# A change to a kernel

A Trainium2 kernel in raw Bass. Each change is traced through the code before it is run; then its result is given, and at the end why.

## The inputs

From the reference program:

~~~python
D_MODEL = 1024
BATCH = 1
SEQ = 256
DEPTH = 2
CHUNK = 64
QBLK = 128
A_HEADS = 4
A_DQK = 64
A_DV = 2 * A_DQK
B_HEADS = 4
B_DH = 128
C_HEADS = 4
C_DK = 128
C_DV = 256
ROPE_BASE = 10000.0
N_BRANCH = 3
D_FF = 2816
CONV_W = 3
LN_EPS = 1e-5
ALPHA = (2 * DEPTH) ** 0.25
BETA = (8 * DEPTH) ** -0.25
SPLITS = (A_HEADS * 2 * A_DQK, A_HEADS * 2 * A_DQK, A_HEADS * A_DV,
          B_HEADS * B_DH, B_HEADS * B_DH, B_HEADS * B_DH, B_HEADS,
          C_HEADS * C_DK, C_HEADS * C_DK, C_HEADS * C_DV, C_HEADS * C_DV,
          N_BRANCH * D_MODEL)
D_IN = int(sum(SPLITS))
SPLIT_IDX = tuple(int(v) for v in np.cumsum(SPLITS)[:-1])
N_MIXERS = 2
N_EVEN = (DEPTH + 1) // 2
N_ODD = DEPTH // 2
ALPHA_2 = (2.0 * DEPTH) ** 0.25
BETA_INIT = (8.0 * DEPTH) ** -0.25
GDN_K_HEADS = 4
GDN_V_HEADS = 8
GDN_HEAD_K = 128
GDN_HEAD_V = 128
GDN_KDIM = GDN_K_HEADS * GDN_HEAD_K
GDN_VDIM = GDN_V_HEADS * GDN_HEAD_V
GDN_CONV = 4
GDN_CHUNK = 64
GDN_QKV = 2 * GDN_KDIM + GDN_VDIM
def setup_inputs(seed=0):
    out = dict(first_inputs(seed))
    for name, value in second_inputs(seed + 1).items():
        if name != "x":
            out[name + "_2"] = value
    return out
def setup_inputs(seed=0):
    import zlib
    import numpy as np
    out = dict(_drawn_inputs(seed))
    spreads = {}
    factors = {'b_in': 4.112,
     'lam_q1': 43.81,
     'lam_k1': 5.207,
     'lam_q2': 8.0,
     'lam_k2': 5.32,
     'g_diff': 8.0,
     'g_ret': 8.0,
     'b_conv': 8.0,
     'a_norm_w_2': 18.332,
     'b_b_in_2': 5.057,
     'b_sinks_2': 8.0,
     'rel_bias_2': 3.052}
    for name, (base, spread) in spreads.items():
        noise = np.random.default_rng([zlib.crc32(name.encode()), seed]).standard_normal(out[name].shape)
        drawn = base * np.exp(spread * noise) if base else spread * noise
        out[name] = __import__('jax').numpy.asarray(drawn.astype(out[name].dtype))
    for name, factor in factors.items():
        out[name] = (out[name] * factor).astype(out[name].dtype)
    return out
~~~

## The kernel

This version passes the check below. Parts that the changes do not touch are left out, as marked.

~~~python
from contextlib import ExitStack
import math
import numpy as np
import concourse.bass as bass
from concourse import mybir
ALU = mybir.AluOpType
ACT = mybir.ActivationFunctionType
F32 = mybir.dt.float32
F32R = mybir.dt.float32r
AX = mybir.AxisListType.X
P = 128
S = 256
NT = S // P
D = 1024
KD = D // P
# ... lines 16 to 23 left out
GK, GV, GD = 4, 8, 128
# ... lines 25 to 211 left out
        self.order, self.count = order, count
# ... lines 213 to 221 left out
        slot, before, per = self.place(at, name)
# ... lines 223 to 225 left out
    def full(self, at, name):
        slot, before, per = self.place(at, name)
        v = at.value(per, before + 1)
        return self.filled[slot], v * self.unit
# ... lines 230 to 234 left out
    def vacated(self, at, name):
        slot, before, per = self.place(at, name)
        return self.freed[slot], at.value(per, before + 2)
# ... lines 238 to 248 left out
    def vacated(self, e, j):
        return self.freed[j % E_SLOTS], e * (E_LOADS // E_SLOTS) + (j // E_SLOTS + 2)
    def fills(self, j):
        return self.filled[j % E_SLOTS], 16
    def full(self, e, j):
        return self.filled[j % E_SLOTS], (e * (E_LOADS // E_SLOTS) + (j // E_SLOTS + 1)) * 16
# ... lines 255 to 260 left out
        self.n, self.at = 0, None
    def count(self):
        self.n += 1
        return self.n
    def enter(self, part, turn=None):
        self.at, self.n = Pass(part, turn), 0
def program(nc, ins, out):
    ctx = ExitStack()
    with ctx:
# ... lines 270 to 293 left out
        hT = sb("hT", [P, KD, S])
# ... lines 295 to 310 left out
        def view(at, *dims, of=None):
            n = int(np.prod(dims))
            v = (arena if of is None else of)[:, at:at + n]
            if len(dims) == 1:
                return v
            names = "abc"[:len(dims)]
            return v.rearrange("p (" + " ".join(names) + ") -> p " + " ".join(names),
                               **dict(zip(names, dims)))
        def both(high, low, *dims):
            return view(high, *dims, of=arena_parts), view(low, *dims, of=arena_parts)
        ident, ones = const("ident"), const("ones")
        steps, causal, blocks = const("steps"), const("causal"), const("blocks")
        upto = steps[:, P:2 * P]
        levels = const("levels").rearrange("p (n i) -> p n i", n=LEVELS)
        decay = const("decay").rearrange("p (h i) -> p h i", h=C_HEADS)
        cos = const("cos").rearrange("p (t f) -> p t f", t=NT)
        sin = const("sin").rearrange("p (t f) -> p t f", t=NT)
        below = const("below").rearrange("p (a b) -> p a b", a=NE)
        mod = view(0, 4, 512)
        forget = view(2048, NT, B_HEADS, S)
        zA = view(4096, NT, 1536)
        zB = view(7168, NT, 1544)
        zCqk = view(10256, NT, 1024)
        zCv = view(12304, NT, 1024)
        zCg = view(14352, NT, 1024)
        aT = view(16400, 8, S)
        bT = view(18448, 8, S)
        cT = view(20496, 8, S)
        forget_neg = view(20496, NT, B_HEADS, P)
        gA, gB, gC = h, view(16400, NT, 1024), zA[:, :, 512:1536]
        yA, yB, yC = zA[:, :, 0:512], zB[:, :, 0:512], zCqk
        ada_slots = view(18448, 2, HALF)
        hTs = hT_high, hT_low
        yATs = hT_high[:, 0:4, :], hT_low[:, 0:4, :]
        yBTs = hT_high[:, 4:8, :], hT_low[:, 4:8, :]
        yCTs = both(18448, 20496, KD, S)
        mix, mixTs = zCv, both(14352, 2048, KD, S)
        hid1 = both(4096, 9728, FF1 // P, S)
        gT = view(0, 16, S)
        gq, gk = gT[:, 0:4, :], gT[:, 4:8, :]
        gz = view(4096, NT, 1024)
        gvb = view(6144, NT, GV, P)
        gkn = view(8192, NT, GK, P)
        go = view(9216, NT, 1024)
        gsq = view(9216, 8, S)
        eights = "p (a i) -> p a i"
        gdec = view(11264, GV, P), view(20480, GV, P)
# ... lines 358 to 364 stand in the diff
        gst = view(19456, GV, P)
        gplus, gminus, gpair = gbT, gu, gt
        goTs = both(0, 2048, KD, S)
        hid2 = both(0, 15872, FF2 // P, S)
        relw = view(5632, WQ_HEADS, 384)
        wbias = view(11776, WQ_HEADS, S)
        relspread = h[:, :, :].rearrange("p t (a i) -> p (t a) i", i=P)
        wq = view(0, NT, 1024)
        wkv = view(2048, NT, 256)
        wkd = view(2560, NT, 256)
        wqT = view(3072, 8, S)
        wkT = view(5120, 2, S)
        wo = view(15872, NT, 1024)
        woTs = both(0, 3072, KD, S)
        hidTs = both(0, 3584, FFE // P, P)
        select = view(7168, NT, P, of=arena_parts)
        weigh = view(7424, NT, P)
        weighT = view(7680, NT, P)
        chosenTs = both(8192, 9216, KD, P)
        chosen_out = probsT[:, :, :, :].rearrange("p a b i -> p a (b i)")
        hid_tok = scores[:, 0, :, :]
        xins = [m[:, :, :].rearrange("p (t a) s -> p t (a s)", t=NT) for m in (hT_high, hT_low)]
        nmax = small[:, 0:4].rearrange("p (b m) -> p b m", b=2)
        rsum = small[:, 4:8].rearrange("p (b m) -> p b m", b=2)
        lam = small[:, 8:12]
        stats = small[:, 12:36].rearrange("p (a s) -> p a s", a=4)
        meanvar = small[:, 36:52].rearrange("p (a s) -> p a s", a=8)
        inv = small[:, 52:60]
        logf = small[:, 60:76]
        beta = small[:, 76:92]
        decays = small[:, 92:108]
        cums = small[:, 108:140]
        egc = small[:, 140:156]
        egl = small[:, 156:172]
        tmp = small[:, 172:204]
        esink = small[:, 204:208].rearrange("p (b m) -> p b m", b=2)
        route = sb("route", [P, 2, NT, NE + 1])
        gates, places = route[:, 0, :, 0:NE], route[:, 1, :, 0:NE]
        now = small[:, 208:212].rearrange("p (a t) -> p a t", a=2)
# ... lines 404 to 408 left out
        nw = acted[:, 0, 0:P]
# ... lines 410 to 448 left out
        psum = Banks(BANKS, [sem(f"product_done{i}") for i in range(BANKS)],
                    [sem(f"bank_freed{i}") for i in range(BANKS)], 1, {p: [] for p, _ in PASSES}, JOBS)
        consts_in, x_in, c_in = sem("consts_in"), sem("x_in"), sem("c_in")
        out_written, bias_out, bias_in = sem("out_written"), sem("bias_out"), sem("bias_in")
        pe_step, act_done, dve_done = sem("pe_step"), sem("act_done"), sem("dve_done")
# ... lines 454 to 488 left out
        def _(sp):
# ... lines 490 to 497 left out
            def row_source(at, name, turn):
# ... lines 499 to 505 left out
                return src.to_broadcast([P, 512])
# ... lines 507 to 589 left out
        def _(pe):
# ... lines 591 to 593 left out
            def hand_back():
                while used:
                    w, job = used.pop()
                    pe.wait_ge(*psum.full(at, job))
                    pe.nop().then_inc(*weights.frees(at, w))
# ... lines 599 to 604 left out
            def chunk(name, w, src, kt, width, after=None):
                halves = (kt * width + HALF - 1) // HALF
                each = kt // halves
                for half in range(halves):
# ... lines 609 to 617 left out
                    for t in range(NT):
# ... lines 619 to 621 left out
                        for k in range(each):
# ... lines 623 to 627 left out
                            if k == 0:
                                hand_back()
# ... lines 630 to 640 left out
            def transposes(name, src, tiles, signal, first, waits_each=1, halves_each=0):
                hand_back()
# ... lines 643 to 652 left out
            def up(tiles):
                for j in range(tiles):
# ... lines 655 to 659 left out
                    for g in range(2):
                        for k in range(KD):
# ... lines 662 to 665 left out
                            if k == 0:
                                hand_back()
                    last.then_inc(*psum.fills(at, ("up", j)))
                    used.append((("up", j, 0), ("up", j)))
            def down(hid, tiles):
# ... lines 671 to 675 left out
                for c in range(tiles // 2):
                    w = ("down", c, 0)
                    parts_ = [v.rearrange("p (k n) -> p k n", k=2) for v in split_weights(w)]
                    for i in range(2):
# ... lines 680 to 682 left out
                        for j, (_, t, n) in enumerate(jobs):
# ... lines 684 to 686 left out
                            hand_back()
# ... lines 688 to 693 left out
                    else:
                        used.append((w, jobs[-1]))
                        hand_back()
# ... lines 697 to 725 left out
            def attend_T(kind, h_, t, u, maps):
                hand_back()
# ... lines 728 to 748 left out
            with pe.Fori(0, DEPTH) as l:
                at = Pass("layer", l)
                transposes("hT", x, KD, h_ready, 1, 0)
                for c in range(4):
                    ada_column(c)
                for n in range(6):
                    kind, c = ("A", n) if n < 3 else ("B", n - 3)
                    run(chunk((kind, c), (kind, c), hTs, KD, 512, 0 if n == 0 else None))
                    if n:
                        hand_back()
# ... lines 759 to 769 left out
                next(bg)
                hand_back()
# ... lines 772 to 774 left out
                for h_ in range(A_HEADS):
                    for t in range(NT):
                        attend("A", h_, t, aT[:, h_, :], aT[:, 4 + h_, :], 2)
                        next(bg)
# ... lines 779 to 783 left out
                next(bg)
                hand_back()
# ... lines 786 to 790 left out
                for h_ in range(B_HEADS):
                    for t in range(NT):
                        attend("B", h_, t, bT[:, h_, :], bT[:, 4 + h_, :], 1)
                        next(bg)
# ... lines 795 to 802 left out
                next(bg)
                pe.wait_ge(*qkT_ready.nth(at, 12))
                for h_ in range(C_HEADS):
# ... lines 806 to 811 left out
                    next(bg)
                    hand_back()
# ... lines 814 to 844 left out
            def qkv(i):
# ... lines 846 to 850 left out
                for g in range(2):
                    for k in range(KD):
# ... lines 853 to 856 left out
                        if k == 0:
                            hand_back()
# ... lines 859 to 884 left out
            for n, i in enumerate(QKV):
                qkv(i)
                if n in (2, 4, 5, 6, 7):
                    hand_back()
# ... lines 889 to 904 left out
                    for t in range(NT):
                        four(("kn", t), gk[:, :, toks[t]])
                if n == 6:
                    cum_log(1)
                    for t in range(NT):
                        pe.wait_ge(*psum.vacated(at, ("kn", t)))
                        four(("kT", t), gkn[:, t, :, :])
            for t in range(NT):
                pe.wait_ge(*psum.vacated(at, ("kT", t)))
                heads(("kk", t), lambda i: gk[:, i, toks[t]], lambda i: gk[:, i, toks[t]])
                heads(("qk", t), lambda i: gk[:, i, toks[t]], lambda i: gq[:, i, toks[t]])
            def decay_T(t):
                for q in range(2):
                    pe.wait_ge(*g_exp.nth(at, 2 * t + q + 1))
                    four(("DT", t, q), gdec[t][:, fours[q], :])
            def pair_T(t):
                for q in range(2):
                    pe.wait_ge(*g_pair.nth(at, 2 * t + q + 1))
                    four(("AT", t, q), gpair[t][:, fours[q], :])
            def mask_U(t, lv):
                pe.wait_ge(*g_mask.nth(at, 2 * lv + t + 1))
                for q in range(2):
                    if lv > 1:
                        pe.wait_ge(*psum.vacated(at, ("V", t, lv - 1, q)))
                    elif lv:
                        pe.wait_ge(*psum.vacated(at, ("U", t, 0, q)))
                    heads(("U", t, lv, q), lambda i: gbT[t][:, 4 * q + i, :],
                          lambda i: gt[t][:, 4 * q + i, :] if lv else ident)
            def tokens_v(t):
                pe.wait_ge(*g_silu.nth(at, 8))
                for q in range(2):
                    four(("vn", t, q), gT[:, 8 + 4 * q:12 + 4 * q, toks[t]])
            def zs():
                for c in range(2):
                    yield from chunk(("z", c), ("z", c), hTs, KD, 512)
            zg = zs()
            decay_T(0)
            next(zg)
# ... lines 943 to 954 stand in the diff
                for t in range(NT):
                    if lv == 1:
                        pe.wait_ge(*g_first.nth(at, t + 1))
                    for q in range(2):
                        pe.wait_ge(*psum.vacated(at, ("U", t, lv, q)))
                        if lv > 1:
                            pe.wait_ge(*psum.vacated(at, ("VT", t, lv - 1, q)))
# ... lines 962 to 969 stand in the diff
                heads(("vnew", 0, q), lambda i: gtT[0][:, 4 * q + i, :], lambda i: gvb[:, 0, 4 * q + i, :])
            pe.wait_ge(*g_kd.nth(at, 2))
# ... lines 972 to 977 stand in the diff
            for q in range(2):
                heads(("ob", 0, q), lambda i: gaq[0][:, 4 * q + i, :], lambda i: gvn[0][:, 4 * q + i, :])
            for q in range(2):
                pe.wait_ge(*psum.vacated(at, ("st", q)))
                heads(("oa", q), lambda i: gq[:, (4 * q + i) // 2, toks[1]], lambda i: gst[:, 4 * q + i, :])
            for q in range(2):
                pe.wait_ge(*psum.vacated(at, ("vn", 1, q)))
                pe.wait_ge(*psum.vacated(at, ("wT", q)))
                pe.wait_ge(*psum.vacant(at, ("vnew", 1, q)))
                bank = banks[psum.slot(at, ("vnew", 1, q))]
                for i in range(4):
                    hh = 4 * q + i
# ... lines 990 to 995 stand in the diff
                heads(("ob", 1, q), lambda i: gaq[1][:, 4 * q + i, :], lambda i: gvn[1][:, 4 * q + i, :])
            transposes("goT", go, KD, y_ready, 1, 1, 1)
            for n in range(2):
                run(chunk(("gout", n), ("gout", n), goTs, KD, 512, None if n else 4))
            transposes("fxT", x, KD, h_ready, 2, 0, 1)
            pe.wait_ge(*group_split.nth(at, 12))
            up(FF2 // P)
            hand_back()
            pe.wait_ge(*rel_spread.nth(at, 1))
            pe.wait_ge(*rows.full(at, ("hot", 0)))
            hot = rows.slot(at, ("hot", 0))
            for h_ in range(WQ_HEADS):
                pe.wait_ge(*psum.vacant(at, ("rel", h_)))
                bank = banks[psum.slot(at, ("rel", h_))]
                mm(bank[:, 0:384], relspread[0:BUCKETS, h_, :], R[0:BUCKETS, hot, 0:384],
                   start=True, stop=True).then_inc(*psum.fills(at, ("rel", h_)))
            down(hid2, FF2 // P)
            transposes("wxT", x, KD, h_ready, 4, 0, 1)
            for c in range(2):
                run(chunk(("wq", c), ("wq", c), hTs, KD, 512, None if c else 12))
            run(chunk(("wkv", 0), ("wkv", 0), hTs, KD, 256))
            hand_back()
            pe.wait_ge(*zB_ready.nth(at, 1))
            transposes("wqT", wq, 8, None, 0)
            transposes("wkT", wkd, 2, None, 0)
            pe.wait_ge(*qkT_ready.nth(at, 6))
            u = 0
            def window_out(u):
                ph, pt = divmod(u, NT)
                g = ph // 4
                attend_out("W", ph, pt, u, lambda m, kt: wkv[:, kt, 128 + g * 64:192 + g * 64], 2)
            for hp in range(WQ_HEADS // 2):
                for t in range(NT):
                    attend("W", hp, t, wqT[:, hp, :], wkT[:, hp // 4, :], 2)
                    if u:
                        attend_T("W", (u - 1) // NT, (u - 1) % NT, u - 1, 2)
                    if u > 1:
                        window_out(u - 2)
# ... lines 1034 to 1042 left out
            hand_back()
# ... lines 1044 to 1160 left out
        def _(act):
# ... lines 1162 to 1177 left out
            def high(n):
                for _ in range(n):
                    w = next(state["split"])
                    act.wait_ge(*high_vacant(a.at, w))
                    act.wait_ge(*weights.full(a.at, w))
                    width = W_WIDTH.get(w[0], HALF)
                    for cols in (slice(0, width // 2), slice(width // 2, width)):
                        do(high_slot(a.at, w)[:, cols], raw(a.at, w)[:, cols],
                           ACT.Copy).then_inc(main_highs.filled[main_highs.slot(a.at, w)], 1)
            def high_tiles(name, n, dst, shift=None):
                if shift is not None:
                    act.wait_ge(*mod_ready.nth(a.at, 1 + shift // 16))
                for q in range(n):
                    for t in range(NT):
# ... lines 1192 to 1201 left out
                        for i in range(4):
                            f = 4 * q + i
                            o = do(hT[:, f, cols], bank[:, i * P:(i + 1) * P], ACT.Identity,
# ... lines 1205 to 1207 left out
                        do(d, hT[:, 4 * q:4 * q + 4, cols], ACT.Copy).then_inc(*group_high.event(a.at))
# ... lines 1209 to 1238 left out
            def hidden(n, func, conv):
                for j in range(n):
                    act.wait_ge(*psum.full(a.at, ("up", j)))
                    bank = banks[psum.slot(a.at, ("up", j))]
                    high(1)
# ... lines 1244 to 1255 left out
            with act.Fori(0, DEPTH) as l:
                a.enter("layer", l)
                state["var"], state["split"] = 0, iter(SPLIT["layer"])
                high(2)
                high_tiles("hT", 2, hTs, shift=0)
# ... lines 1261 to 1263 left out
                high(8)
                tiles("aT", 2, aT, qkT_ready)
                high(4)
                high(2)
                for u in range(8):
                    exps(u, u % NT, 2)
                    evict_probsT("A", u // NT, u % NT, u, 1)
                    high(1)
# ... lines 1272 to 1279 left out
                high(1)
                for u in range(8, 16):
                    exps(u, u % NT, 1)
                    evict_probsT("B", (u - 8) // NT, u % NT, u, 1)
                    high(1)
# ... lines 1285 to 1287 left out
                high(1)
# ... lines 1289 to 1291 left out
                for n, g in enumerate((gA, gB, gC)):
# ... lines 1293 to 1295 left out
                    high(2 if n < 2 else 1)
# ... lines 1297 to 1299 left out
                high(2)
                high_tiles("yC", 2, yCTs)
                high(6)
                high_tiles("mT", 2, mixTs)
                high(4)
# ... lines 1305 to 1307 left out
                high(9)
                root(2)
                assert next(state["split"], None) is None
# ... lines 1311 to 1315 left out
            high(2)
            high_tiles("gxT", 2, hTs)
            high(1)
# ... lines 1319 to 1337 left out
            for n, p in enumerate(QKV):
# ... lines 1339 to 1344 left out
                high(1)
# ... lines 1346 to 1349 left out
                    do(beta, beta, ACT.Sigmoid)
                    do(tmp[:, 0:16], tmp[:, 0:16], ACT.Exp)
                    do(cums[:, 0:8], cums[:, 0:8], ACT.Exp).then_inc(*g_gated.event(a.at))
                if n == 2:
                    act.wait_ge(*g_gate.nth(a.at, 2))
                    do(tmp[:, 0:16], tmp[:, 0:16], ACT.Ln).then_inc(*g_gated.event(a.at))
                if n == 5:
                    act.wait_ge(*g_gate.nth(a.at, 3))
                    do(egc, cums[:, 0:16], ACT.Exp)
                    do(egl, egl, ACT.Exp).then_inc(*g_gated.event(a.at))
                    decay(0)
                if n == 6:
                    act.wait_ge(*g_gate.nth(a.at, 4))
                    do(norms, norms, ACT.Sqrt).then_inc(*g_gated.event(a.at))
            for t in range(NT):
                carry(("kT", t), gk[:, :, t * P:(t + 1) * P])
            silu(7)
            decay(1)
            for t in range(NT):
                act.wait_ge(*psum.full(a.at, ("qk", t)))
                bank = banks[psum.slot(a.at, ("qk", t))]
                do(gaq[t].rearrange("p (a b) i -> p a b i", b=2),
                   bank[:, :].rearrange("p (a i) -> p a i", a=4).unsqueeze(2).to_broadcast([P, 4, 2, P]),
                   ACT.Copy).then_inc(*psum.frees(a.at, ("qk", t)))
            def z_in(c):
                for t in range(NT):
                    act.wait_ge(*psum.full(a.at, ("z", c, t)))
                    bank = banks[psum.slot(a.at, ("z", c, t))]
                    do(gz[:, t, c * 512:(c + 1) * 512], bank[:, :], ACT.Silu).then_inc(*psum.frees(a.at, ("z", c, t)))
            def scaled_v(t):
                for q in range(2):
                    act.wait_ge(*psum.full(a.at, ("vn", t, q)))
                    bank = banks[psum.slot(a.at, ("vn", t, q))]
                    for i in range(4):
                        hh = 4 * q + i
                        o = do(gvb[:, t, hh, :], bank[:, i * P:(i + 1) * P], ACT.Copy,
                               scale=beta[:, 8 * t + hh:8 * t + hh + 1])
                    o.then_inc(*psum.frees(a.at, ("vn", t, q)))
            for q in range(2):
# ... lines 1389 to 1412 stand in the diff
            high_tiles("goT", 2, goTs)
            high(4)
            root(2)
            high_tiles("fxT", 2, hTs)
            hidden(FF2 // P, ACT.Silu, False)
            high(11)
            root(2)
            high_tiles("wxT", 2, hTs)
            high(5)
            tiles("wqT", 2, wqT, qkT_ready)
            tiles("wkT", 1, wkT, qkT_ready, width=2)
            for u in range(16):
                exps(u, u % NT, 2, sink=True)
                if u:
                    evict_probsT("W", (u - 1) // NT, (u - 1) % NT, u - 1, 2)
            evict_probsT("W", 7, 1, 15, 2)
            high_tiles("woT", 2, woTs)
            high(3)
            for j in range(RAISED - 1):
                raise_slot(0, j)
            root(2)
            high_tiles("mxT", 2, hTs)
            raise_slot(0, RAISED - 1)
            assert next(state["split"], None) is None
            act.wait_ge(*route_pre.nth(a.at, 1))
            do(tmp[:, 0:16], tmp[:, 0:16], ACT.Exp).then_inc(*route_exp.event(a.at))
            act.wait_ge(*route_exp.last(a.at))
            def high_part(job, d):
                act.wait_ge(*psum.full(a.at, job))
                bank = banks[psum.slot(a.at, job)]
                n = d.shape[1]
                do(d, bank[:, 0:n * P].rearrange("p (a i) -> p a i", a=n), ACT.Copy
                   ).then_inc(*group_high.event(a.at))
                act.wait_ge(*group_high.last(a.at))
            def gathered():
                for q in range(2):
                    high_part(("chosen", q), chosenTs[0][:, 4 * q:4 * q + 4, :])
            gathered()
            act.nop().then_inc(act_done, 1)
            act.wait_ge(act_done, a.count())
            act.sem_clear(act_done)
            def expert(e, first, upto, gather_next):
# ... lines 1455 to 1464 left out
                for j in range(first, RAISED):
                    raise_slot(e, next(todo))
                for c in range(n):
                    raise_slot(e, next(todo))
                    raise_slot(e, next(todo))
# ... lines 1470 to 1478 left out
                raise_slot(e, next(todo))
# ... lines 1480 to 1502 left out
        def _(dve):
# ... lines 1504 to 1515 left out
            def low(n):
                for _ in range(n):
                    w = next(state["split"])
                    width = W_WIDTH.get(w[0], HALF)
                    for n, cols in enumerate((slice(0, width // 2), slice(width // 2, width))):
                        dve.wait_ge(*main_highs.part(v.at, w, n + 1))
                        tt(lows(v.at, w)[:, cols], raw(v.at, w)[:, cols],
                           high_slot(v.at, w)[:, cols].bitcast(F32), ALU.subtract
                           ).then_inc(*low_ready.event(v.at))
# ... lines 1525 to 1528 left out
            def low_tiles(name, n, dst, shifted=False):
                for q in range(n):
                    for t in range(NT):
# ... lines 1532 to 1536 left out
                        if shifted:
                            tt(dst[1][:, f, cols], hT[:, f, cols], hi, ALU.subtract
# ... lines 1539 to 1602 left out
            def layernorm(name):
# ... lines 1604 to 1615 left out
                for n in range(2):
# ... lines 1617 to 1621 left out
                    tt(half, half, g.unsqueeze(1).to_broadcast([P, NT, 512]), ALU.mult).then_inc(dve_done, 1)
                    dve.wait_ge(dve_done, v.count())
                    tt(half, half, b.unsqueeze(1).to_broadcast([P, NT, 512]), ALU.add).then_inc(dve_done, 1)
# ... lines 1625 to 1658 left out
            def hidden(n, hid):
                for j in range(n):
                    low(1)
                    finish_hidden(j, hid, False)
            def hidden_conv(n, hid, taps):
                for j in range(n):
# ... lines 1665 to 1667 left out
                    low(1)
# ... lines 1669 to 1707 left out
            with dve.Fori(0, DEPTH) as l:
# ... lines 1709 to 1723 left out
                low(2)
                low_tiles("hT", 2, hTs, shifted=True)
# ... lines 1726 to 1749 left out
                for n in range(6):
                    kind, c = ("A", n) if n < 3 else ("B", n - 3)
                    z, ready = (zA, zA_ready) if n < 3 else (zB, zB_ready)
                    low(1)
                    ada(4 + n, 0)
                    low(1)
# ... lines 1756 to 1764 left out
                low(2)
# ... lines 1766 to 1813 left out
                def spread_forget():
                    for t in range(NT):
                        V.tensor_copy(forget[:, t, :, :], f3[:, t, :].unsqueeze(2).to_broadcast([P, B_HEADS, S])).then_inc(dve_done, 1)
                        dve.wait_ge(dve_done, v.count())
                    for t in range(NT):
                        i = ts(forget_neg[:, t, :, :], f3[:, t, :].unsqueeze(2).to_broadcast([P, B_HEADS, P]),
# ... lines 1820 to 1826 left out
                for u in range(8):
# ... lines 1828 to 1840 left out
                    if u % 2 == 0:
                        next(bg)
                    if u:
                        a_out(u - 1)
                    low(1)
# ... lines 1846 to 1849 left out
                next(bg)
                a_out(7)
                low(1)
# ... lines 1853 to 1862 left out
                def scale_a():
# ... lines 1864 to 1866 left out
                    for t in range(NT):
                        ya = yA[:, t, :].rearrange("p (h f) -> p h f", h=A_HEADS)
                        tt(ya, ya, invs[:, 4 * t:4 * t + 4].unsqueeze(2).to_broadcast([P, A_HEADS, P]), ALU.mult).then_inc(dve_done, 1)
# ... lines 1870 to 1873 left out
                def rotate(t):
                    for s in range(2):
# ... lines 1876 to 1878 left out
                        cs = cos[:, t, :].unsqueeze(1).to_broadcast([P, C_HEADS, 64])
                        sn = sin[:, t, :].unsqueeze(1).to_broadcast([P, C_HEADS, 64])
# ... lines 1881 to 1892 left out
                for u in range(8, 16):
# ... lines 1894 to 1899 left out
                    if u % 2:
                        next(bg)
                    if u > 8:
                        b_out(u - 1)
                    low(1)
# ... lines 1905 to 1912 left out
                low(1)
                for h_ in range(C_HEADS):
# ... lines 1915 to 1923 left out
                    if h_ % 2 == 0:
                        next(bg)
                    low(1)
# ... lines 1927 to 1936 left out
                next(bg)
                low(1)
# ... lines 1939 to 1950 left out
                for t in range(NT):
# ... lines 1952 to 1962 left out
                    low(1)
                dve.nop().then_inc(*rows.frees(v.at, ("gret", 0)))
                dve.nop().then_inc(*rows.frees(v.at, ("gret", 1)))
                for b_, g in enumerate((gA, gB, gC)):
# ... lines 1967 to 1983 left out
                    low(2 if b_ < 2 else 0)
                dve.nop().then_inc(*h_ready.event(v.at))
                low(2)
                low_tiles("mT", 2, mixTs)
                low(2)
                residual(outs("out")[0:2], 0, ALPHA)
                low(2)
# ... lines 1991 to 1997 left out
                low(2)
                ada(10, 0)
                low(1)
                ada(10, 1)
                low(2)
                ada_in(10)
                ada(11, 0)
                low(1)
                ada(11, 1)
                low(3)
# ... lines 2008 to 2010 left out
                assert next(state["split"], None) is None
# ... lines 2012 to 2017 left out
            low(2)
# ... lines 2019 to 2030 left out
            V.tensor_copy(nw, par[:, 16:144]).then_inc(*rows.frees(v.at, ("gpar", 0)))
# ... lines 2032 to 2034 left out
            low(1)
            def spread8(col):
                return col.unsqueeze(2).to_broadcast([P, GV, P])
            def pairs8(t):
                return gkn[:, t, :, :].unsqueeze(2).to_broadcast([P, GK, 2, P])
# ... lines 2040 to 2044 left out
            eye = ident.unsqueeze(1).to_broadcast([P, GV, P])
# ... lines 2046 to 2048 left out
            def mask_decays(t):
                for q in range(2):
                    dve.wait_ge(*psum.full(v.at, ("G", t, q)))
                    bank = banks[psum.slot(v.at, ("G", t, q))]
                    tt(gdec[t][:, halves[q], :], bank[:, :].rearrange("p (a i) -> p a i", a=4),
                       causal[:, P:2 * P].unsqueeze(1).to_broadcast([P, 4, P]), ALU.add
# ... lines 2055 to 2057 left out
            for n, p in enumerate(QKV):
# ... lines 2059 to 2072 left out
                if n not in (1, 2):
                    low(1)
                if n == 1:
                    dve.wait_ge(*g_gated.nth(v.at, 1))
                    ts(t16, t16, 1.0, None, ALU.add).then_inc(*g_gate.event(v.at))
                    low(1)
                if n == 2:
# ... lines 2080 to 2082 left out
                    stt(d16, d16, -1.0, cums[:, 0:8].unsqueeze(1).to_broadcast([P, NT, GV]), ALU.mult, ALU.mult
                        ).then_inc(*g_decays.event(v.at))
                    dve.wait_ge(*g_decays.last(v.at))
                    low(1)
# ... lines 2087 to 2104 left out
                if n == 6:
# ... lines 2106 to 2108 left out
                    for t in range(NT):
                        dve.wait_ge(*psum.full(v.at, ("kn", t)))
                        bank = banks[psum.slot(v.at, ("kn", t))]
                        tt(gkn[:, t, :, :], bank[:, :].rearrange("p (a i) -> p a i", a=4),
                           norms[:, 4 * t:4 * t + 4].unsqueeze(2).to_broadcast([P, 4, P]), ALU.mult
# ... lines 2114 to 2118 left out
                bank = banks[psum.slot(v.at, ("kk", t))]
                for q in range(2):
                    dve.wait_ge(*g_exp.nth(v.at, 2 * t + q + 1))
                    for i in range(4):
                        hh = 4 * q + i
                        o = stt(gpair[t][:, hh, :], bank[:, hh // 2 * P:(hh // 2 + 1) * P], b16[:, t, hh:hh + 1],
                                gdec[t][:, hh, :], ALU.mult, ALU.mult)
                    o.then_inc(*g_pair.event(v.at))
                dve.wait_ge(*g_pair.last(v.at))
                dve.nop().then_inc(*psum.frees(v.at, ("kk", t)))
            def query_key(t):
                dve.wait_ge(*psum.vacated(v.at, ("qk", t)))
                for q in range(2):
                    dve.wait_ge(*psum.full(v.at, ("DT", t, q)))
                    bank = banks[psum.slot(v.at, ("DT", t, q))]
                    g = gaq[t][:, halves[q], :]
                    tt(g, g, bank[:, :].rearrange("p (a i) -> p a i", a=4), ALU.mult
                       ).then_inc(*psum.frees(v.at, ("DT", t, q)))
            def mask_pair(t, lv):
                if lv:
                    dve.wait_ge(*psum.full(v.at, ("U", t, lv - 1, 1)))
                else:
                    for q in range(2):
                        dve.wait_ge(*psum.vacated(v.at, ("AT", t, q)))
                tt(gbT[t], gaT[t], levels[:, lv, :].unsqueeze(1).to_broadcast([P, GV, P]), ALU.mult
                   ).then_inc(*g_mask.event(v.at))
            def first_T(t):
                dve.wait_ge(*g_mask.nth(v.at, t + 1))
                tt(gtT[t], eye, gbT[t], ALU.subtract).then_inc(*g_first.event(v.at))
            def first(t):
                for q in range(2):
                    dve.wait_ge(*psum.full(v.at, ("U", t, 0, q)))
                    bank = banks[psum.slot(v.at, ("U", t, 0, q))]
                    tt(gt[t][:, halves[q], :], ident.unsqueeze(1).to_broadcast([P, 4, P]),
                       bank[:, :].rearrange("p (a i) -> p a i", a=4), ALU.subtract
                       ).then_inc(*psum.frees(v.at, ("U", t, 0, q)))
            def update(name, m, t, lv, q):
                job = (name, t, lv, q)
                dve.wait_ge(*psum.full(v.at, job))
# ... lines 2158 to 2163 stand in the diff
            pair(1)
            mask_pair(0, 0)
            query_key(1)
            mask_pair(1, 0)
            first_T(0)
            first(0)
# ... lines 2170 to 2177 stand in the diff
            for lv in range(1, LEVELS):
                if lv < LEVELS - 1:
                    for t in range(NT):
                        mask_pair(t, lv + 1)
                for t in range(NT):
                    for q in range(2):
                        if lv > 1:
                            dve.wait_ge(*psum.vacated(v.at, ("VT", t, lv - 1, q)))
                        if lv < LEVELS - 1:
                            update("V", gt, t, lv, q)
                        update("VT", gtT, t, lv, q)
                if lv == 1:
                    tt(split8(gdec[0]), pairs8(0), split8(spread8(l16[:, 0, :])), ALU.mult).then_inc(*g_kd.event(v.at))
                    tt(cums[:, 0:8], e16[:, 1, :], b16[:, 1, :], ALU.mult).then_inc(dve_done, 1)
                    dve.wait_ge(dve_done, v.count())
                if lv == 2:
                    tt(split8(gdec[1]), pairs8(1), split8(spread8(cums[:, 0:8])), ALU.mult).then_inc(*g_kd.event(v.at))
                    ts(qscale.rearrange("p (a b) -> p a b", b=2), norms[:, 8:16].unsqueeze(2).to_broadcast([P, 8, 2]),
# ... lines 2196 to 2209 stand in the diff
                    dve.wait_ge(*psum.full(v.at, job))
                    bank = banks[psum.slot(v.at, job)]
                    V.tensor_copy(gvn[t][:, halves[q], :], bank[:, :].rearrange("p (a i) -> p a i", a=4)
                                  ).then_inc(*psum.frees(v.at, job))
            sq = gu[0].rearrange("p a i -> p (a i)")
            def square(t):
                tt(sq, go[:, t, :], go[:, t, :], ALU.mult).then_inc(dve_done, 1)
                dve.wait_ge(dve_done, v.count())
                var = tmp[:, 8 * t:8 * t + 8]
                V.reduce_sum(var, gu[0], axis=AX).then_inc(dve_done, 1)
                dve.wait_ge(dve_done, v.count())
                stt(var, var, 1.0 / P, qsquare[:, 8 * t:8 * t + 8], ALU.mult, ALU.mult).then_inc(dve_done, 1)
                dve.wait_ge(dve_done, v.count())
                ts(var, var, GDN_EPS, None, ALU.add).then_inc(*g_var.event(v.at))
            def normalise(t):
                var = tmp[:, 8 * t:8 * t + 8]
                dve.wait_ge(*g_std.nth(v.at, t + 1))
                V.reciprocal(var, var).then_inc(dve_done, 1)
                dve.wait_ge(dve_done, v.count())
                tt(var, var, qscale[:, 8 * t:8 * t + 8], ALU.mult).then_inc(dve_done, 1)
                dve.wait_ge(dve_done, v.count())
                for q in range(2):
                    o3 = go[:, t, q * 512:(q + 1) * 512].rearrange("p (h f) -> p h f", h=4)
                    tt(o3, o3, tmp[:, 8 * t + 4 * q:8 * t + 4 * q + 4].unsqueeze(2).to_broadcast([P, 4, P]),
                       ALU.mult).then_inc(dve_done, 1)
                    dve.wait_ge(dve_done, v.count())
                    i = tt(go[:, t, q * 512:(q + 1) * 512], go[:, t, q * 512:(q + 1) * 512],
                           gz[:, t, q * 512:(q + 1) * 512], ALU.mult)
                    if t or q:
                        i.then_inc(*y_ready.event(v.at))
            new_v(0)
            for q in range(2):
                dve.wait_ge(*psum.full(v.at, ("oa", q)))
                bank = banks[psum.slot(v.at, ("oa", q))]
                tt(go[:, 1, q * 512:(q + 1) * 512].rearrange("p (a i) -> p a i", a=4),
                   bank[:, :].rearrange("p (a i) -> p a i", a=4),
                   e16[:, 1, 4 * q:4 * q + 4].unsqueeze(2).to_broadcast([P, 4, P]), ALU.mult
                   ).then_inc(*psum.frees(v.at, ("oa", q)))
            for q in range(2):
# ... lines 2249 to 2254 stand in the diff
                dve.wait_ge(*psum.full(v.at, ("ob", 1, q)))
                bank = banks[psum.slot(v.at, ("ob", 1, q))]
                cols = go[:, 1, q * 512:(q + 1) * 512]
                tt(cols, cols, bank[:, :], ALU.add).then_inc(*psum.frees(v.at, ("ob", 1, q)))
# ... lines 2259 to 2264 stand in the diff
            residual(outs("gout")[0:2], None, ALPHA)
            low(2)
            residual(outs("gout")[2:4], None, ALPHA)
            layernorm("ln1")
            low_tiles("fxT", 2, hTs)
            dve.wait_ge(*rows.full(v.at, ("relb", 0)))
            r = R[:, rows.slot(v.at, ("relb", 0)), :]
            V.tensor_copy(relspread[0:BUCKETS, :, :], r[0:BUCKETS, 0:WQ_HEADS].unsqueeze(2)
                                       .to_broadcast([BUCKETS, WQ_HEADS, P])).then_inc(*rel_spread.event(v.at))
            dve.wait_ge(*rel_spread.last(v.at))
            dve.nop().then_inc(*rows.frees(v.at, ("relb", 0)))
            hidden(FF2 // P, hid2)
            dve.wait_ge(*rows.full(v.at, ("tmask", 0)))
            r = R[:, rows.slot(v.at, ("tmask", 0)), :]
            for h_ in range(WQ_HEADS):
                add_row(("rel", h_), r, relw[:, h_, :], width=384)
            dve.nop().then_inc(*bias_made.event(v.at))
            dve.nop().then_inc(*rows.frees(v.at, ("tmask", 0)))
            dve.nop().then_inc(*rows.frees(v.at, ("hot", 0)))
            low(11)
            residual(DOWN, None, ALPHA)
            layernorm("ln2")
            low_tiles("wxT", 2, hTs)
            for c in range(2):
                low(2 - c)
                chunk_in("wq", c, lambda t: wq[:, t, c * 512:(c + 1) * 512])
            low(2)
            dve.wait_ge(*rows.full(v.at, ("wkv", 0)))
            r = R[:, rows.slot(v.at, ("wkv", 0)), :]
            for t in range(NT):
                add_row(("wkv", 0, t), r, wkv[:, t, :], width=256)
            dve.nop().then_inc(*rows.frees(v.at, ("wkv", 0)))
            for t in range(NT):
                i = V.tensor_copy(wkd[:, t, :].rearrange("p (g d f) -> p g d f", g=2, d=2),
                                  wkv[:, t, 0:128].rearrange("p (g f) -> p g f", g=2).unsqueeze(2)
                                  .to_broadcast([P, 2, 2, WD]))
                if t == 0:
                    i.then_inc(dve_done, 1)
# ... lines 2303 to 2309 left out
            def w_out(u):
# ... lines 2311 to 2313 left out
                tt(wo[:, t, hp * P:(hp + 1) * P].rearrange("p (m f) -> p m f", m=2),
                          bank[:, 0:P].rearrange("p (m f) -> p m f", m=2),
                          rinv[:, u % 3, :].unsqueeze(2).to_broadcast([P, 2, WD]), ALU.mult).then_inc(*psum.frees(v.at, ("Wo", hp, t)))
# ... lines 2317 to 2334 left out
            low(2)
            lower_slot(0, 0)
            residual(outs("wout")[0:2], None, ALPHA)
            low(1)
# ... lines 2339 to 2343 left out
            assert next(state["split"], None) is None
# ... lines 2345 to 2353 left out
            tt(tm, lg, nmax[:, 0, :].unsqueeze(2).to_broadcast([P, NT, NE]), ALU.subtract).then_inc(dve_done, 1)
# ... lines 2355 to 2357 left out
            for t in range(NT):
                other = lg[:, t, :].unsqueeze(1).to_broadcast([P, NE, NE])
                own = lg[:, t, :].unsqueeze(2).to_broadcast([P, NE, NE])
# ... lines 2361 to 2379 left out
            tt(gates, gates, nmax[:, 0, :].unsqueeze(2).to_broadcast([P, NT, NE]), ALU.mult).then_inc(dve_done, 1)
# ... lines 2381 to 2384 left out
            V.tensor_copy(work[:, 0:3 * NE], bank[:, 0:3 * NE]).then_inc(*psum.frees(v.at, ("count", 0)))
# ... lines 2386 to 2397 left out
            more_all = more.unsqueeze(1).to_broadcast([P, NE, NE])
# ... lines 2399 to 2404 left out
            tt(hits, number.unsqueeze(1).to_broadcast([P, OVER, NE]),
               index[:, 0:OVER].unsqueeze(2).to_broadcast([P, OVER, NE]), ALU.is_equal).then_inc(dve_done, 1)
            dve.wait_ge(dve_done, v.count())
            tt(hits, hits, more.unsqueeze(1).to_broadcast([P, OVER, NE]), ALU.mult).then_inc(dve_done, 1)
            dve.wait_ge(dve_done, v.count())
            tt(hits, hits, index[:, 0:NE].unsqueeze(1).to_broadcast([P, OVER, NE]), ALU.mult).then_inc(dve_done, 1)
# ... lines 2411 to 2451 left out
            def expert(e, first, upto, own, gather_next, block):
# ... lines 2453 to 2467 left out
                for j in range(first, LOWERED):
                    lower_slot(e, next(todo))
                for c in range(FFE // 256):
                    lower_slot(e, next(todo))
                    lower_slot(e, next(todo))
# ... lines 2473 to 2483 left out
                lower_slot(e, next(todo))
# ... lines 2485 to 2548 left out
    at = 0
# ... lines 2550 to 2554 left out
def pack(i):
# ... lines 2556 to 2558 left out
    for l in range(DEPTH):
# ... lines 2560 to 2579 left out
        slots = [ada[2 * name[1] + name[2]] if name[0] == "ada" else next(slots) for name in W_LOADS["layer"]]
# ... lines 2581 to 2636 left out
~~~

## The check

Each version is built for the chip and then run in the instruction-level simulator with its race detector on. The run must end, and the outputs must be finite and agree with the reference within bounds. A version can fail by a data race, a semaphore race, a deadlock, NaN or inf, wrong values, a read of memory that it has not written, or a refusal by the build. The simulator fills memory that was never written with NaN and refuses most reads of bytes that still belong to an earlier tile.

## Change 1, to the kernel above

~~~diff
--- before.py
+++ after.py
@@ -358,7 +358,7 @@
         gaT = view(12288, GV, P), view(21504, GV, P)
         gbT = view(13312, GV, P), h[:, 0, :].rearrange(eights, i=P)
         gt = view(14336, GV, P), work[:, :].rearrange(eights, i=P)
-        gtT = view(15360, GV, P), hT[:, 0:4, :].rearrange("p a (b i) -> p (a b) i", i=P)
+        gtT = view(15360, GV, P), view(2048, GV, P)
         gu = view(16384, GV, P), h[:, 1, :].rearrange(eights, i=P)
         gaq = view(17408, GV, P), scores[:, :, :, :].rearrange("p a b (c i) -> p (a b c) i", i=P)
         gvn = view(18432, GV, P), probsT[:, :, :, :].rearrange("p a b i -> p (a b) i")
@@ -943,12 +943,12 @@
             pair_T(0)
             decay_T(1)
             next(zg)
+            hand_back()
+            tokens_v(0)
             pair_T(1)
             mask_U(0, 0)
-            next(zg)
+            tokens_v(1)
             mask_U(1, 0)
-            next(zg)
-            hand_back()
             for lv in range(1, LEVELS):
                 for t in range(NT):
                     mask_U(t, lv)
@@ -962,8 +962,6 @@
                         if lv < LEVELS - 1:
                             heads(("V", t, lv, q), lambda i: gtT[t][:, 4 * q + i, :], lambda i: gu[t][:, 4 * q + i, :])
                         heads(("VT", t, lv, q), lambda i: gu[t][:, 4 * q + i, :], lambda i: gtT[t][:, 4 * q + i, :])
-                if lv < 3:
-                    tokens_v(lv - 1)
             for q in range(2):
                 pe.wait_ge(*psum.vacated(at, ("vn", 0, q)))
                 pe.wait_ge(*psum.vacated(at, ("VT", 0, LEVELS - 1, q)))
@@ -972,6 +970,7 @@
             for q in range(2):
                 pe.wait_ge(*psum.vacated(at, ("VT", 1, LEVELS - 1, q)))
                 heads(("wT", q), lambda i: gdec[1][:, 4 * q + i, :], lambda i: gtT[1][:, 4 * q + i, :])
+            next(zg)
             for q in range(2):
                 pe.wait_ge(*psum.vacated(at, ("vnew", 0, q)))
                 heads(("st", q), lambda i: gdec[0][:, 4 * q + i, :], lambda i: gvn[0][:, 4 * q + i, :])
@@ -990,6 +989,8 @@
                     mm(bank[:, i * P:(i + 1) * P], gtT[1][:, hh, :], gvb[:, 1, hh, :], start=True, stop=False)
                     last = mm(bank[:, i * P:(i + 1) * P], gaT[1][:, hh, :], gst[:, hh, :], start=False, stop=True)
                 last.then_inc(*psum.fills(at, ("vnew", 1, q)))
+            next(zg)
+            hand_back()
             for q in range(2):
                 pe.wait_ge(*psum.vacated(at, ("DT", 1, q)))
                 pe.wait_ge(*psum.vacated(at, ("vnew", 1, q)))
@@ -1389,24 +1390,24 @@
                 carry(("AT", 0, q), gaT[0][:, halves[q], :])
             high(1)
             z_in(0)
+            high(1)
+            scaled_v(0)
             for q in range(2):
                 carry(("AT", 1, q), gaT[1][:, halves[q], :])
-            high(1)
-            z_in(1)
+            scaled_v(1)
             for lv in range(1, LEVELS):
                 for t in range(NT):
                     for q in range(2):
                         carry(("U", t, lv, q), gu[t][:, halves[q], :])
-                if lv < 3:
-                    scaled_v(lv - 1)
-                elif lv < 5:
-                    high(1)
             for q in range(2):
                 carry(("wT", q), gaT[1][:, halves[q], :], scale=-1.0)
             for q in range(2):
                 carry(("st", q), gst[:, halves[q], :])
             for q in range(2):
                 carry(("ob", 0, q), go[:, 0, q * 512:(q + 1) * 512].rearrange("p (a i) -> p a i", a=4))
+            high(1)
+            z_in(1)
+            high(1)
             for t in range(NT):
                 act.wait_ge(*g_var.nth(a.at, t + 1))
                 do(tmp[:, 8 * t:8 * t + 8], tmp[:, 8 * t:8 * t + 8], ACT.Sqrt).then_inc(*g_std.event(a.at))
@@ -2158,6 +2159,12 @@
                 bank = banks[psum.slot(v.at, job)]
                 mq = m[t][:, halves[q], :]
                 tt(mq, mq, bank[:, :].rearrange("p (a i) -> p a i", a=4), ALU.subtract).then_inc(*psum.frees(v.at, job))
+            def weigh_z(c):
+                for t in range(NT):
+                    dve.wait_ge(*psum.vacated(v.at, ("z", c, t)))
+                z4 = gz[:, :, c * 512:(c + 1) * 512].rearrange("p t (h f) -> p t h f", h=4)
+                tt(z4, z4, nw.unsqueeze(1).unsqueeze(1).to_broadcast([P, NT, 4, P]), ALU.mult).then_inc(dve_done, 1)
+                dve.wait_ge(dve_done, v.count())
             pair(0)
             query_key(0)
             low(1)
@@ -2170,8 +2177,8 @@
             dve.wait_ge(*g_first.nth(v.at, 1))
             mask_pair(0, 1)
             low(1)
+            dve.wait_ge(*psum.full(v.at, ("vn", 1, 1)))
             first(1)
-            dve.wait_ge(*psum.full(v.at, ("z", 1, 1)))
             first_T(1)
             dve.wait_ge(*g_first.nth(v.at, 2))
             mask_pair(1, 1)
@@ -2196,14 +2203,8 @@
                        GD ** -0.5, None, ALU.mult).then_inc(dve_done, 1)
                     dve.wait_ge(dve_done, v.count())
                     tt(qsquare, qscale, qscale, ALU.mult)
-                if lv in (3, 4):
-                    t = lv - 3
-                    for c in range(2):
-                        dve.wait_ge(*psum.vacated(v.at, ("z", c, t)))
-                    z3 = gz[:, t, :].rearrange("p (h f) -> p h f", h=GV)
-                    tt(z3, z3, nw.unsqueeze(1).to_broadcast([P, GV, P]), ALU.mult).then_inc(dve_done, 1)
-                    dve.wait_ge(dve_done, v.count())
-                    low(1)
+                if lv == 3:
+                    weigh_z(0)
             def new_v(t):
                 for q in range(2):
                     job = ("vnew", t, q)
@@ -2249,6 +2250,8 @@
                 dve.wait_ge(*psum.vacated(v.at, ("ob", 0, q)))
             square(0)
             new_v(1)
+            low(1)
+            weigh_z(1)
             normalise(0)
             for q in range(2):
                 dve.wait_ge(*psum.vacated(v.at, ("oa", q)))
@@ -2259,6 +2262,7 @@
             for q in range(2):
                 dve.wait_ge(*psum.vacated(v.at, ("ob", 1, q)))
             square(1)
+            low(1)
             normalise(1)
             low_tiles("goT", 2, goTs)
             low(2)
~~~

### Trace

Step 1. The diff, in order.
- `gtT[1]` moves from `hT[:, 0:4, :]` to arena columns 2048..3071.
- PE: `hand_back()` and `tokens_v(0)` after the second `next(zg)`, `tokens_v(1)` after `mask_U(0, 0)`. The third and fourth `next(zg)` and the old `hand_back()` leave this place, and `tokens_v(lv - 1)` leaves the level loop.
- PE: the third `next(zg)` lands after the `wT` products, the fourth with `hand_back()` after `("vnew", 1, q)`.
- ACT: `scaled_v` moves forward; `z_in(1)` and two `high(1)` move behind `("ob", 0, q)`.
- DVE: new `weigh_z(c)`; the wait on `("z", 1, 1)` becomes one on `("vn", 1, 1)`, placed before `first(1)`. The weighing at levels 3 and 4 becomes `weigh_z(0)` at level 3 and `weigh_z(1)` after `new_v(1)`. Two `low(1)` move late.

Step 2. New bytes of `gtT[1]`. `gT = view(0, 16, S)` covers 0..4095 and `gT[:, 8:12, :]` is exactly 2048..3071, the transposed v heads of q = 0 for both token tiles. The readers are `four(("vn", t, q), gT[:, 8 + 4 * q:12 + 4 * q, toks[t]])`. The first writer is `first_T(1)`. Can it run before the last reader? DVE now has `dve.wait_ge(*psum.full(v.at, ("vn", 1, 1)))` ahead of it. The Trainium skill's TensorE page says matmuls start and complete in program order, so the increment from the last vn product covers all four vn jobs. The later overlap with `goTs` low at 2048 is written only after the goT transposes, which PE issues behind the last users of `gtT[1]`, wT and `("vnew", 1, q)`. That overlap is ordered too.

Step 3. Moved operands. `z4` has shape [128, 2, 4, 128], three free dimensions, the same count as `pairs8` in a passing `tt`. `nw` [128, 128] with two unsqueezes broadcasts to the same shape, and both are in SBUF. c = 0 covers columns 0..511 of both tiles and c = 1 covers 512..1023, so each element is weighed once. `weigh_z(1)` and its `dve_done` wait precede `normalise(0)`, which reads `gz[:, 0, :]`. Values agree with the old split by t.

Step 4. Weight counts. ACT had 1 + 1 + 2 `high(1)` here and now has 1 + 1 + 1 + 1. DVE had two early `low(1)` and two at levels 3 and 4; now two early, one after `new_v(1)`, one after `square(1)`. The totals stay 4 and 4. Does the second early `high(1)` starve for a slot? If two high slots exist, it needs `("z", 0)` half 1 given back; the added `hand_back()` after the second `next(zg)` does that without any z(1) work. The slot count is in left-out lines.

Step 5. How a z chunk uses PSUM. `halves = (kt * width + HALF - 1) // HALF` and `each = kt // halves`. The value of HALF is not printed, but kt * width = 8 * 512 = 4096, the 256-wide pieces hold 8 * 256 = 2048, and each 512-wide A and B column of the layer pass has two `low(1)`. This gives HALF = 2048, halves = 2, each = 4. A half is thus a split of the contraction, with all 512 columns and both t. Jobs `("z", c, 0)` and `("z", c, 1)` open in half 0 and finish in half 1. Four `next(zg)` match two chunks times two halves. Between a chunk's two nexts, two banks hold unfinished sums.

Step 6. Bank rotation. `psum = Banks(BANKS, ...)` has one filled and one freed semaphore per bank, and `{p: [] ...}` is an empty order per pass. PE is traced before ACT and DVE, so the natural reading is that names are placed in PE's order, round the banks. The body of `place` is left out. A product such as `bank[:, :]` fills 512 fp32, one 2 KiB bank, and the PSUM page gives eight per partition, so BANKS is at most 8.

Step 7. First z chunk under 8 banks, with z(0,0) numbered a: z(0,1) a+1, AT(0) a+2 and a+3, DT(1) a+4 and a+5. The second `next(zg)` then finishes z(0). Next come vn(0) a+6 and a+7, and AT(1,0) at a+8, which needs z(0,0) freed by `z_in(0)`. ACT reaches `z_in(0)` after AT(0) and one `high(1)`, so progress holds. vn(1,0) lands at a+12, the bank of DT(1,0), freed by `query_key(1)`. DVE issues that before its new vn wait, and U(0,0) needs only `mask_pair(0, 0)`. No cycle in this part.

Step 8. Middle trip, level 1. `gvb` is filled by `scaled_v` before the level carries, and PE places U(t, 1, q), V, VT in the old relative order, with no open z bank. These jobs are finished by PE as issued and freed by ACT carries and DVE `update`.

Step 9. Second z chunk, opened by the third `next(zg)` after wT. Number z(1,0) as b:
- z(1,0) b, z(1,1) b+1, both unfinished
- st 0, 1: b+2, b+3
- ob(0) 0, 1: b+4, b+5
- oa 0, 1: b+6, b+7
- vnew(1,0): b+8, which is b modulo 8

Before vnew(1,0), PE executes `pe.wait_ge(*psum.vacant(at, ("vnew", 1, q)))`. That asks for the release of z(1,0), which is `psum.frees(a.at, ("z", c, t))` inside `z_in(1)`. `z_in(1)` first waits on `psum.full(a.at, ("z", 1, 0))`. That fill comes from half 1, in the fourth `next(zg)`, which stands behind both vnew(1, q) on the same PE queue. PE waits for ACT, and ACT waits for a PE instruction behind the blocked wait.

Step 10. Could the count be off by a job, or the fill come in half 0? st, ob(0), oa each loop over q in range(2), giving six jobs plus the two z jobs, eight before vnew(1,0). A fill after half 0 would release a bank with half the contraction, and `z_in` reads each bank once, so the job must end in half 1. With fewer banks the collision comes sooner. In the old order only U(1, 0, 0..1) separated the two halves of z(1), so this wrap never arose.

Step 11. A second hold on ACT: `high(1)` before `z_in(1)` takes the first gout weight. With two high slots it needs z(1) half 0 returned, which happens in the third `next(zg)`. It is not a separate cycle. The DVE `low(1)` after `new_v(1)` sits behind vnew(1) and stops as well.

Step 12. Weighing. The aliasing of `gtT[1]` is closed by the vn wait, and no value fault was found. The bank wrap in step 9 is met on every schedule if banks rotate in order of placement. The remaining doubt is the unseen body of `place`. The forecast is that the run stops with PE at the vacancy wait for `("vnew", 1, 0)` and ACT before or inside `z_in(1)`: a deadlock.

Verdict before the run: it deadlocks (chance of passing: 9 in 100).

### Result

The version deadlocked.

~~~text
DeadlockException: Deadlock detected!
simulate(): machine quiescent with 43 timeline(s) still parked — deadlock:
  core 0 I-1003: parked on SemWait { wait: SyncWait { sync_type: semaphore, id: 104, ant_name: Some("weights_freed0"), wait_mode: sem_ge_imm, wait_value: Some(51), wait_reg: None }, receive_overhead_ns: 0 }
  core 0 I-13407: parked on SemWait { wait: SyncWait { sync_type: semaphore, id: 146, ant_name: Some("product_done6"), wait_mode: sem_ge_imm, wait_value: Some(63), wait_reg: None }, receive_overhead_ns: 8 }
  core 0 I-17767: parked on SemWait { wait: SyncWait { sync_type: semaphore, id: 146, ant_name: Some("product_done6"), wait_mode: sem_ge_imm, wait_value: Some(64), wait_reg: None }, receive_overhead_ns: 7 }
  core 0 I-1972: parked on SemWait { wait: SyncWait { sync_type: semaphore, id: 216, ant_name: Some("bias_made"), wait_mode: sem_ge_imm, wait_value: Some(1), wait_reg: None }, receive_overhead_ns: 8 }
  core 0 I-7232: parked on SemWait { wait: SyncWait { sync_type: semaphore, id: 154, ant_name: Some("bank_freed6"), wait_mode: sem_ge_imm, wait_value: Some(64), wait_reg: None }, receive_overhead_ns: 29 }
[cut]
~~~

## Trying a fix

Step 9 found it. The printed part shows PE at `bank_freed6` 64, ACT's `z_in(1)` likely at `product_done6` 63, DVE's `new_v(1)` likely at 64: z(1,0) and vnew(1,0) share bank 6. The fourth `next(zg)` must precede the vnew(1) waits.

~~~diff
--- before.py
+++ after.py
@@ -980,4 +980,6 @@
                 pe.wait_ge(*psum.vacated(at, ("st", q)))
                 heads(("oa", q), lambda i: gq[:, (4 * q + i) // 2, toks[1]], lambda i: gst[:, 4 * q + i, :])
+            next(zg)
+            hand_back()
             for q in range(2):
                 pe.wait_ge(*psum.vacated(at, ("vn", 1, q)))
@@ -990,6 +992,4 @@
                     last = mm(bank[:, i * P:(i + 1) * P], gaT[1][:, hh, :], gst[:, hh, :], start=False, stop=True)
                 last.then_inc(*psum.fills(at, ("vnew", 1, q)))
-            next(zg)
-            hand_back()
             for q in range(2):
                 pe.wait_ge(*psum.vacated(at, ("DT", 1, q)))
~~~

Both z(1) banks are filled after `oa`, so `z_in(1)` can release them before `vnew(1, q)` reuses them. ACT had likely already passed the `high(1)` before `z_in(1)`, and the two early splits on each engine likely cover z(1). `hand_back()` moves too, returning the z weights for the late `high(1)` and `low(1)`. Bank order is unchanged. The risk is a race hidden by the deadlock, in the moved `gtT[1]` or the late weight splits. Chance of passing: 83 in 100.

The patched version passed the check.

The run confirms that finishing z(1) before the vnew(1) jobs removes the deadlock; no race or value fault shows in the simulator (the patched version was not run on a chip). The patch cures the fault and gives up the placing of z(1)'s second half behind vnew(1). "must precede the vnew(1) waits" is too strong: by the bank count, opening z(1) after those jobs would also avoid the wrap, though that was not tried. Which engine waited rests on left-out lines.

## Why change 1 failed

The deciding rule is that a bank is reused only after its release, and its release needs a fill that an in-order queue has already issued. It comes from the code and the message. Before the change only `U(1, 0, q)` stood between the halves of z(1), so no job there took an open bank. A chip would hang too: these are real semaphore waits, and the Trainium skill's page on debugging hangs names unsatisfiable waits as a cause.

The trace in hindsight. The forecast was right. Step 9 decided it; its count of two z jobs plus six recounts to eight, and the run bears it out.

Step 11 is the weak one: "A second hold on ACT: `high(1)` before `z_in(1)`" is no hold, since z(1) half 0 is returned in the third `next(zg)`. ACT was likely waiting inside `z_in(1)`, so that `high(1)` had already been passed.

Steps 5 and 6 rested on left-out lines for HALF, BANKS and `place`; the result supports a z job left unfinished between its halves and reuse of its bank by vnew(1,0). Step 2's aliasing and step 3's operands are kept unchanged in the patched version, which passed.

To carry over. When the pieces of a split accumulation are moved apart on PE, count the bank jobs placed between the opening and the completing piece: if a job there takes the open bank again, its vacancy wait can never be met.
